# A change to a kernel

A Trainium2 kernel in Tile. Each change is traced through the code before it is run; then its result is given, and at the end why.

## The inputs

From the reference program:

~~~python
D_MODEL = 1024
BATCH = 1
SEQ = 128
DEPTH = 1
DEC_BATCH = 1
DEC_SEQ = 512
PAST_LEN = 128
GRID_W = 64
N_HEADS = 8
HEAD_DIM = 64
V_DIM = 2 * HEAD_DIM
D_ATTN = N_HEADS * 2 * HEAD_DIM
N_POOL_GROUPS = 4
POOL_WINDOWS = (2, 4, 8, 16)
D_POOL = D_MODEL // 2
POOL_GROUP_DIM = D_POOL // N_POOL_GROUPS
D_FF = 2816
CONV_W = 3
ROPE_BASE = 10000.0
Q_BLOCK = 128
EPS = 1e-6
D_IN = D_POOL + 3 * D_ATTN + 2 * D_MODEL
kernel_name = "hybrid_pool_diffattn_prefix_dit_step"
_drawn_inputs = setup_inputs
def setup_inputs(seed: int = 0) -> dict:
    key = jax.random.key(seed)
    ks = jax.random.split(key, 26)
    nrm = jax.random.normal
    f32 = jnp.float32
    return {
        "x_prompt": nrm(ks[0], (BATCH, SEQ, D_MODEL), f32),
        "x_sample": nrm(ks[1], (DEC_BATCH, DEC_SEQ, D_MODEL), f32),
        "cache_k": nrm(ks[2], (DEC_BATCH, DEPTH, PAST_LEN, N_HEADS, 2, HEAD_DIM), f32),
        "cache_v": nrm(ks[3], (DEC_BATCH, DEPTH, PAST_LEN, N_HEADS, V_DIM), f32),
        "c": nrm(ks[4], (DEC_BATCH, D_MODEL), f32),
        "c_ctx": nrm(ks[5], (D_MODEL,), f32),
        "w_ada": nrm(ks[6], (DEPTH, D_MODEL, 6 * D_MODEL), f32) * D_MODEL ** -0.5,
        "b_ada": nrm(ks[7], (DEPTH, 6 * D_MODEL), f32) * 0.01,
        "w_in": nrm(ks[8], (DEPTH, D_MODEL, D_IN), f32) * D_MODEL ** -0.5,
        "w_pool": nrm(ks[9], (DEPTH, N_POOL_GROUPS, POOL_GROUP_DIM, POOL_GROUP_DIM), f32) * POOL_GROUP_DIM ** -0.5,
        "pool_scale": 1.0 + 0.1 * nrm(ks[10], (DEPTH, D_POOL), f32),
        "w_proj_a": nrm(ks[11], (DEPTH, D_POOL, D_MODEL), f32) * D_POOL ** -0.5,
        "w_proj_b": nrm(ks[12], (DEPTH, D_ATTN, D_MODEL), f32) * D_ATTN ** -0.5,
        "w_out": nrm(ks[13], (DEPTH, D_MODEL, D_MODEL), f32) * D_MODEL ** -0.5,
        "lam_q1": nrm(ks[14], (DEPTH, HEAD_DIM), f32) * 0.1,
        "lam_k1": nrm(ks[15], (DEPTH, HEAD_DIM), f32) * 0.1,
        "lam_q2": nrm(ks[16], (DEPTH, HEAD_DIM), f32) * 0.1,
        "lam_k2": nrm(ks[17], (DEPTH, HEAD_DIM), f32) * 0.1,
        "subln_w": 1.0 + 0.1 * nrm(ks[18], (DEPTH, V_DIM), f32),
        "norm1_w": 1.0 + 0.1 * nrm(ks[19], (DEPTH, D_MODEL), f32),
        "norm2_w": 1.0 + 0.1 * nrm(ks[20], (DEPTH, D_MODEL), f32),
        "w_ffn_in": nrm(ks[21], (DEPTH, D_MODEL, 2 * D_FF), f32) * D_MODEL ** -0.5,
        "ffn_conv_w": nrm(ks[22], (DEPTH, CONV_W, D_FF), f32) * CONV_W ** -0.5,
        "ffn_conv_b": nrm(ks[23], (DEPTH, D_FF), f32) * 0.01,
        "w_ffn_out": nrm(ks[24], (DEPTH, D_FF, D_MODEL), f32) * D_FF ** -0.5,
        "final_norm_w": 1.0 + 0.1 * nrm(ks[25], (D_MODEL,), f32),
    }
def setup_inputs(seed=0):
    import zlib
    import numpy as np
    out = dict(_drawn_inputs(seed))
    spreads = {}
    factors = {'b_ada': 3.771,
     'lam_q1': 200.0,
     'ffn_conv_b': 8.0,
     'cache_k': 3.519,
     'cache_v': 3.011,
     'lam_q2': 5.131}
    for name, (base, spread) in spreads.items():
        noise = np.random.default_rng([zlib.crc32(name.encode()), seed]).standard_normal(out[name].shape)
        drawn = base * np.exp(spread * noise) if base else spread * noise
        out[name] = __import__('jax').numpy.asarray(drawn.astype(out[name].dtype))
    for name, factor in factors.items():
        out[name] = (out[name] * factor).astype(out[name].dtype)
    return out
~~~

## The kernel

This version passes the check below. Parts that the changes do not touch are left out, as marked.

~~~python
import math
from contextlib import ExitStack
import numpy as np
import concourse.bass as bass
import concourse.tile as tile
from concourse import mybir
from concourse._compat import with_exitstack
from concourse.masks import make_identity
F32 = mybir.dt.float32
F32R = mybir.dt.float32r
AF = mybir.ActivationFunctionType
ALU = mybir.AluOpType
AX = mybir.AxisListType
PSUM = bass.MemoryType.PSUM
P = 128
D = 1024
KD = D // P
LAT = 512
PRO = 128
TOK = LAT + PRO
HALF = TOK // 2
NT = TOK // P
NH = 8
HD = 64
NG = 4
FF = 2816
NF = FF // P
GRID_W = 64
EPS = 1e-6
LAM_INIT = 0.8 - 0.6 * math.exp(-0.3 * 0)
COL_U, COL_Q, COL_K, COL_V, COL_G = 0, 512, 1536, 2560, 3584
V_C, V_CC, V_N1, V_N2, V_PS, V_CW, V_CB, V_SUB, V_END = 0, 8, 16, 24, 32, 36, 102, 124, 125
# ... lines 33 to 52 left out
    pick = np.zeros((40, NH, P), np.float32)
# ... lines 54 to 58 left out
def trunk_kernel(ctx: ExitStack, tc: tile.TileContext, a: dict, o: list):
# ... lines 60 to 69 left out
    w_pa, w_pb, w_out = a["w_proj_a"][0], a["w_proj_b"][0], a["w_out"][0]
    w_fi, w_fo = a["w_ffn_in"][0], a["w_ffn_out"][0]
# ... lines 72 to 74 left out
    def y_rows(t):
        return y_sample[t * P:(t + 1) * P, :] if t < 4 else y_prompt
    const = ctx.enter_context(tc.tile_pool(name="const", bufs=1))
    wpool = ctx.enter_context(tc.tile_pool(name="wpool", bufs=4))
    res = ctx.enter_context(tc.tile_pool(name="res", bufs=1))
# ... lines 80 to 84 left out
        return psS.tile([P, 2, 512], F32, tag="S", name=name)
    def bankP(name):
        return psP.tile([P, 2, 512], F32, tag="P", name=name)
    def bank2(name):
        turn[0] += 1
        return bankP(name) if turn[0] % 3 == 0 else bankS(name)
    def bank1(name):
        return psB.tile([P, 512], F32, tag="B", name=name)
    def f(ap):
        return ap.bitcast(F32)
    def two(ap):
        return ap.rearrange("p (b n) -> p b n", b=2)
    def wload(src, shape, name, eng=nc.vector):
# ... lines 98 to 100 left out
        nc.sync.dma_start(rv.rearrange("p (a b) -> p a b", a=shape[0]), src)
        hi = wpool.tile([P, 1024], F32R, tag="whi", name=f"whi_{name}")
        lo = wpool.tile([P, 1024], F32R, tag="wlo", name=f"wlo_{name}")
        nc.scalar.copy(hi[:, :n], rv)
        eng.tensor_tensor(lo[:, :n], rv, f(hi[:, :n]), ALU.subtract)
        return (hi[:, :n].rearrange("p (a b) -> p a b", a=shape[0]),
                lo[:, :n].rearrange("p (a b) -> p a b", a=shape[0]))
    def wcols(w, c0, ncol, k0, nk, name, eng=nc.vector):
# ... lines 109 to 142 stand in the diff
    vcol = const.tile([P, V_END], F32, tag="vcol", name="vcol")
    sc = const.tile([P, 2, KD], F32, tag="silu", name="silu")
    cst = const.tile([P, KD, 4], F32R, tag="cst", name="cst")
    rcp = const.tile([P, NG, 2, 8], F32, tag="rcp", name="rcp")
    neglam = const.tile([P, 1], F32, tag="neglam", name="neglam")
    sub8 = const.tile([P, 1], F32, tag="sub8", name="sub8")
    modc = {n: const.tile([P, KD, 2], F32, tag=n, name=n) for n in ("sc1", "sh1", "sc2", "sh2")}
    hT = [res.tile([P, KD, TOK], F32R, tag=f"r{i}", name=f"hT{i}") for i in range(2)]
# ... lines 151 to 155 left out
    def put(which, ps, js):
        if which in ("sh1", "sh2"):
            put_shift(modc[which], ps, js)
        else:
            put_scale(modc[which], V_N1 if which == "sc1" else V_N2, ps, js)
    def ada_acc(pool, col, hf, name):
        c0 = col + hf * 512
        acc = pool.tile([P, 2, 512], F32, tag="acc", name=f"acc_{name}{hf}", bufs=2)
        nc.gpsimd.memset(acc, 0.0)
        for c in range(2):
            nc.sync.dma_start(acc[0:1, c, :], b_ada[:, c0:c0 + 512])
        for u in range(4):
            raw = wpool.tile([P, 2, 512], F32, tag="raw", name=f"raw_{name}{hf}{u}", bufs=3)
            nc.sync.dma_start(raw, w_ada[2 * u * P:(2 * u + 2) * P, c0:c0 + 512].rearrange("(k p) n -> p k n", p=P))
            for ki in range(2):
                for c in range(2):
# ... lines 172 to 194 stand in the diff
        nc.vector.reciprocal(r, r)
        return r
    with tc.tile_pool(name="boot", bufs=1, reuse_waits="tile") as boot:
        chunks = [("sh1", 0, 0), ("sc1", D, 0), ("sh1", 0, 1), ("sc1", D, 1)]
        NATIVE = {("sh1", 0): (0, 1, 2, 3)}
        POOLED = {}
        BOOT = "x0 x1 01 x2 01 x3 01 x4 01 11 v 0 11 11 11 1 21"
        vc_ = boot.tile([16, P], F32, tag="vc", name="vc")
        vr = boot.tile([V_END - 16, P], F32, tag="vr", name="vr")
# ... lines 204 to 206 left out
        for t in range(NT):
            xn.append(boot.tile([P, D], F32, tag="xn", name=f"xn{t}", bufs=NT))
# ... lines 209 to 230 left out
            hi = wpool.tile([P, 4, 256], F32R, tag="whi", name=f"whi_qk{i}")
            lo = wpool.tile([P, 4, 256], F32R, tag="wlo", name=f"wlo_qk{i}")
# ... lines 233 to 235 left out
        for which, col, hf in chunks:
            arow[which, hf] = boot.tile([5, 512], F32, tag="rows", name=f"rows_{which}{hf}", bufs=4)
# ... lines 238 to 258 left out
        def x_norm(t):
            junk = boot.tile([P, D], F32, tag="junk", name=f"junk{t}")
            ss = boot.tile([P, 1], F32, tag="ss", name=f"ss{t}", bufs=NT)
            nc.scalar.activation(junk, xn[t], AF.Square, accum_out=ss)
            rr = rstd_of(boot, ss, f"n1_{t}")
            nc.vector.tensor_scalar(xn[t], xn[t], rr, None, ALU.mult)
        def x_turn(t):
            pt = bankS(f"pt{t}")
            for j in range(KD):
                tr(pt[:, j // 4, (j % 4) * P:(j % 4 + 1) * P], xn[t][:, j * P:(j + 1) * P])
# ... lines 269 to 275 stand in the diff
            rows = arow[which, hf]
            ps = bank1(f"ps_{which}{hf}")
            native, pooled = NATIVE.get((which, hf), ()), POOLED.get((which, hf), ())
            parts = {}
            for u in range(4):
                raw = araw[which, hf, u]
                if u in native:
                    parts[u] = ((cck, raw),)
                    continue
                if hf:
                    wh, wl = [boot.tile([P, 2, 512], F32R, tag=t, name=f"{t}_{which}{hf}{u}", bufs=n)
                              for t, n in (("xn", NT), ("araw", 16))]
                else:
                    wh, wl = [wpool.tile([P, 2, 512], F32R, tag=t, name=f"{t}_{which}{hf}{u}") for t in ("whi", "wlo")]
# ... lines 290 to 292 left out
            order = [u for u in range(4) if u not in pooled] + [u for u in pooled]
# ... lines 294 to 312 left out
        def run(gen, n=9):
# ... lines 314 to 318 left out
        pinned[0] = True
# ... lines 320 to 326 left out
        pinned[0] = False
# ... lines 328 to 346 left out
    hp_ = hctx.enter_context(tc.tile_pool(name="hp", bufs=1, reuse_waits="tile", side="right"))
    PADW = 8 + LAT + 16 + PRO + 8
    U = {}
    onecol = hp_.tile([P, 79], F32R, tag="onecol", name="onecol")
    nc.vector.tensor_scalar(onecol, ident[:, 0:1].to_broadcast([P, 79]), 0.0, None, ALU.mult)
    nc.vector.tensor_copy(onecol[:, 39:40], one)
    ssq = hp_.tile([40, HALF], F32, tag="ssq", name="ssq")
# ... lines 354 to 364 stand in the diff
        CK, CV = {}, {}
        def cache_load(kind, i):
            src, dst, n = {"ck": (cache_k, CK, 2), "cv": (cache_v, CV, 1)}[kind]
            dst[i] = att.tile([P, 256], F32, tag=kind, name=f"{kind}{i}", bufs=n)
            nc.sync.dma_start(dst[i], src[:, i * 256:(i + 1) * 256])
        def load_attention():
            nc.sync.dma_start(cos, a["k_cos"])
# ... lines 372 to 386 left out
        def rope(ps, name, scale):
# ... lines 388 to 391 left out
            nc.vector.stream_shuffle(sh, y, SHUF)
            nc.gpsimd.tensor_tensor(y, y, cos, ALU.mult)
            nc.vector.tensor_tensor(sh, sh, sin, ALU.mult)
            nc.vector.tensor_tensor(y, y, sh, ALU.add)
            return y_
        def q_load(h):
# ... lines 398 to 411 stand in the diff
                ps = bank(f"psq{h}")
                yield from proj_steps(ps, w, hT)
            y = rope(ps, f"q{h}", 0.125)
            qd = [att.tile([P, TOK], F32R, tag=f"qd{m}", name=f"qd{m}_{h}") for m in range(2)]
            ql = att.tile([P, TOK], F32R, tag="ql", name=f"ql{h}")
            for r, o, t in MAPS(qd):
                nc.scalar.copy(t[r], y[r])
                nc.vector.tensor_tensor(ql[r], y[r], f(t[r]), ALU.subtract)
                nc.gpsimd.tensor_copy(t[o], f(t[r]))
            Q[h] = qd, ql
        def MAPS(pair):
            lo, hi = slice(0, HD), slice(HD, P)
            return (lo, hi, pair[0]), (hi, lo, pair[1])
        def k_tiles(h):
            K[h] = [hp_.tile([P, KEYS], F32R, tag=f"ks{m}", name=f"ks{m}_{h}", bufs=2) for m in range(2)]
# ... lines 427 to 442 left out
                nk = att.tile([P, P], F32, tag="nk", name=f"nk{h}", bufs=1)
# ... lines 444 to 451 left out
        def k_part(h, ps=None):
            if ps is None:
                w = weights("k", h)
                ps = bankP(f"psk{h}")
                yield from proj_steps(ps, w, hT)
            y = rope(ps, f"k{h}", 1.0)
            k_split(h, y, slice(P, KEYS))
            Y[h] = y
        def v_load(hp):
            return [wcols(w_in, COL_V + hp * 256, 256, 4 * i, 4, f"v{hp}{i}") for i in range(2)]
        def v_part(hp):
            w = weights("v", hp)
            c0 = hp * 256
            vp = [[att.tile([P, n, 256], F32R, tag=f"v{i}{j}", name=f"v{i}{j}_{hp}", bufs=1)
                   for j, n in enumerate((1, 2, 2, 1))] for i in range(2)]
            V[hp] = [[x[0][:, 0, :], x[1][:, 0, :], x[1][:, 1, :], x[2][:, 0, :], x[2][:, 1, :], x[3][:, 0, :]]
                     for x in vp]
            nc.scalar.copy(vp[0][0][:, 0, :], CV[hp])
            nc.vector.tensor_tensor(vp[1][0][:, 0, :], CV[hp], f(vp[0][0][:, 0, :]), ALU.subtract)
            for j, ts in enumerate(((0, 1), (2, 3), (4,))):
                pair = bank1(f"psv{hp}{j}").rearrange("p (t n) -> p t n", t=2)
                for t in ts:
                    for k in range(KD):
                        wh, wl = w[k // 4]
# ... lines 476 to 483 stand in the diff
                    nc.scalar.copy(nv, ps[:, 0, :])
# ... lines 485 to 490 stand in the diff
            mm(out, qd[m][:, q0:q0 + P], k[:, k0:k0 + n], True, False)
            mm(out, ql[r, q0:q0 + P], k[r, k0:k0 + n], False, True)
        def attend(h, t, m):
            name = f"{h}{t}"
            if m == 0:
                Z[h, t] = [att.tile([P, 2], F32, tag=x, name=f"{x}_{name}", bufs=4) for x in ("z", "nm")]
# ... lines 497 to 506 left out
            for i, s, n, bufs in maps:
                nc.vector.tensor_reduce(nm[:, i:i + 1], s, AX.XY, ALU.max, negate=True)
                p = att.tile([P, n], F32, tag=f"p{i}{n}", name=f"p{i}_{name}", bufs=bufs)
                nc.scalar.activation(p.rearrange("p (b n) -> p b n", b=s.shape[1]), s, AF.Exp,
                                     bias=nm[:, i:i + 1], accum_out=z[:, i:i + 1])
# ... lines 512 to 564 left out
        def u_part(g):
            w = weights("u", g)
            ps = bankP(f"psu{g}")
            yield from proj_steps(ps, w, hT)
            u = hp_.tile([P, PADW], F32, tag=("ks0", "ks1", "u2", "u3")[g], name=f"u{g}", bufs=2 if g < 2 else 1)
            nc.gpsimd.memset(u, 0.0)
            nc.scalar.copy(u[:, 8:8 + HALF], ps[:, 0, :HALF])
            nc.scalar.copy(u[:, 8 + HALF:8 + LAT], ps[:, 1, :LAT - HALF])
            nc.scalar.copy(u[:, 24 + LAT:24 + LAT + PRO], ps[:, 1, LAT - HALF:HALF])
            U[g] = u
        def u_pool(g):
# ... lines 576 to 578 left out
            for i in range(g + 1):
                s2 = att.tile([P, PADW], F32, tag="rsh", name=f"s{g}{i}")
                eng.tensor_tensor(s2[:, :n - step], s[:, :n - step], s[:, step:n], ALU.add)
                s, n, step = s2, n - step, step * 2
# ... lines 583 to 595 left out
        Q, K, V, Y, Z, A, TT, PO, SQ = {}, {}, {}, {}, {}, {}, {}, {}, {}
# ... lines 597 to 599 left out
        need += [("u", g) for g in range(NG)]
        loads = {"q": q_load, "k": k_load, "v": v_load, "u": u_load}
        W = {}
        def weights(kind, i):
            n = need.index((kind, i))
            for st in need[n:n + 2]:
# ... lines 606 to 658 stand in the diff
        k_tiles(0)
        between(-1, bankP)
        each(q_part(0, qk0[0]))
# ... lines 662 to 706 stand in the diff
        mrg = mctx.enter_context(tc.tile_pool(name="mrg", bufs=1, reuse_waits="tile"))
        on = [mrg.tile([P, NH, TOK], F32R, tag=f"on{i}", name=f"on{i}") for i in range(2)]
        mix = [mrg.tile([P, NG, TOK], F32R, tag=f"mix{i}", name=f"mix{i}") for i in range(2)]
        tmp = mctx.enter_context(tc.tile_pool(name="mtmp", bufs=4, reuse_waits="tile"))
        G = {}
        def gate_load(j, i):
            return wcols(w_in, COL_G + i * D + j * P, P, 0, KD, f"g{i}{j}")
        def gate_proj(j, i):
            ps = bank2(f"ps_g{i}{j}")
            proj(ps, gate_load(j, i), hT, KD)
            G[j, i] = ps
        def gate_sig(j, i):
            s = tmp.tile([P, TOK], F32, tag="t1", name=f"sg{i}{j}")
            nc.scalar.activation(two(s), G[j, i][:, :, :HALF], AF.Sigmoid)
            return s
        with tc.tile_pool(name="pmix", bufs=1, reuse_waits="tile") as pmx:
            praw = wpool.tile([P, 1024], F32, tag="raw", name="pick_raw", bufs=3)
            nc.sync.dma_start(praw[:40, :], a["k_pick"])
            pick_ = wpool.tile([P, 1024], F32R, tag="whi", name="pick")
            nc.scalar.copy(pick_[:40, :], praw[:40, :])
            pick = pick_[:40, :].rearrange("p (h j) -> p h j", h=NH)
            rh = pmx.tile([40, HALF], F32R, tag="rh", name="rh")
            rl = pmx.tile([40, HALF], F32R, tag="rl", name="rl")
            def head_scales():
                rr = ssq
                nc.scalar.activation(rr, ssq, AF.Sqrt, bias=eps[:40], scale=1.0 / P)
                nc.vector.reciprocal(rr, rr)
                nc.scalar.copy(rh, rr)
                nc.vector.tensor_tensor(rl, rr, f(rh), ALU.subtract)
            def head_norm(h):
                y = pmx.tile([P, TOK], F32, tag="t0", name=f"on32_{h}", bufs=2)
                for b in range(2):
# ... lines 739 to 760 stand in the diff
                    bs = slice(b * HALF, (b + 1) * HALF)
                    pm = bank1(f"pm{g}{b}")[:, :HALF]
                    mm3(pm, wh[:, g, :], wl[:, g, :], ah[:, 0, bs], al[:, 0, bs], True, True)
                    nc.scalar.activation(mix[0][:, g, bs], pm, AF.Copy, scale=ps_)
# ... lines 765 to 824 stand in the diff
        woB = [wo.tile([P, 3, D], F32R, tag=f"woB{i}", name=f"woB{i}") for i in range(2)]
        def wo_of(i, k):
            return woA[i][:, k, :] if k < 5 else woB[i][:, k - 5, :]
        for k in range(KD):
            raw = wpool.tile([P, 1024], F32, tag="raw", name=f"raw_wo{k}", bufs=3)
# ... lines 830 to 858 stand in the diff
                    if j % 2:
# ... lines 860 to 867 stand in the diff
    nc.gpsimd.dma_start(fw, a["final_norm_w"].unsqueeze(0).broadcast_to([P, D]))
    GRP = 11
    def gate2():
# ... lines 871 to 886 stand in the diff
        nc.scalar.copy(two(av), pa[:, :, :HALF])
        nc.scalar.activation(two(cv), pa[:, :, :HALF], AF.Identity, bias=vcol[:, V_CB + i:V_CB + i + 1], scale=w[1])
        for s0, s1 in ((0, LAT), (LAT, TOK)):
            nc.vector.scalar_tensor_tensor(cv[:, s0 + 1:s1], av[:, s0:s1 - 1], w[0], cv[:, s0 + 1:s1],
                                           ALU.mult, ALU.add)
            nc.vector.scalar_tensor_tensor(cv[:, s0:s1 - 1], av[:, s0 + 1:s1], w[2], cv[:, s0:s1 - 1],
                                           ALU.mult, ALU.add)
        nc.scalar.activation(cv, cv, AF.Silu)
# ... lines 895 to 913 stand in the diff
        gB = [ffn.tile([P, GRP - 8, TOK], F32R, tag=f"gB{i}", name=f"gB{g}{i}", bufs=1) for i in range(2)]
        def g_of(i, j):
            return gA[i][:, j, :] if j < 8 else gB[i][:, j - 8, :]
        for j in range(GRP):
            ffn_tile(g * GRP + j, g_of(0, j), g_of(1, j))
            next(later, None)
# ... lines 920 to 928 stand in the diff
            blocks = [[u] for u in units]
            if last:
                blocks = blocks[:-3] + [units[-3:]]
            hs = slice(hf * 512, hf * 512 + 512)
            for blk in blocks:
                w = {}
                for u, n in blk:
                    wh, wl = wcols(w_fo, hf * 512, 512, g * GRP + u, n, f"fo{g}{hf}{u}")
                    for j in range(n):
# ... lines 938 to 953 stand in the diff
_OUTS = [(1, PRO, D), (1, LAT, D), (1, 1, PRO, NH, 2, HD), (1, 1, PRO, NH, P)]
def kernel(**inputs):
    import concourse.bacc as _bacc
    from concourse.bass_utils import run_bass_kernel_spmd as _run
    nc = _bacc.Bacc("TRN2", target_bir_lowering=False, num_devices=1)
    arrays, args = {}, {}
# ... lines 960 to 969 left out
~~~

## The check

Each version is built for the chip and then run in the instruction-level simulator with its race detector on. The run must end, and the outputs must be finite and agree with the reference within bounds. A version can fail by a data race, a semaphore race, a deadlock, NaN or inf, wrong values, a read of memory that it has not written, or a refusal by the build. The simulator fills memory that was never written with NaN and refuses most reads of bytes that still belong to an earlier tile. Tile gives a tile its slot at its first write; tiles of one tag take their slots in the order in which the code first writes them, while other ready work may be reordered; a deadlock over slots is found when the kernel is built.

## Change 1, to the kernel above

~~~diff
--- before.py
+++ after.py
@@ -109,34 +109,42 @@
         src = w[k0 * P:(k0 + nk) * P, c0:c0 + ncol].rearrange("(k p) n -> p k n", p=P)
         return wload(src, (nk, ncol), name, eng)
     pinned = [False]
-    clock = [0.0]
-    def pin(ins, cols):
+    def pin(ins):
         if pinned[0]:
             tc.keep_in_program_order(ins)
-            clock[0] += cols / 2400
     def mm(out, s, m, start, stop):
-        pin(nc.tensor.matmul(out, s, m, start=start, stop=stop), m.shape[-1])
+        pin(nc.tensor.matmul(out, s, m, start=start, stop=stop))
     def tr(out, x):
-        pin(nc.tensor.transpose(out, x, ident), 2 * P)
+        pin(nc.tensor.transpose(out, x, ident))
     def mm3(out, sh, sl, mh, ml, start, stop):
         mm(out, sh, mh, start, False)
         mm(out, sh, ml, False, False)
         mm(out, sl, mh, False, stop)
-    def proj(ps, w, act, nk, c0=0, halves=((0, 1),)):
+    def proj(ps, w, act, nk, c0=0, halves=(0, 1)):
         (wh, wl), (ah, al) = w, act
-        for bs in halves:
-            for k in range(nk):
-                for i, (s, m) in enumerate(((wh, ah), (wh, al), (wl, ah))):
-                    for b in bs:
-                        nc.tensor.matmul(ps[:, b, :HALF], s[:, k, c0:c0 + P],
-                                         m[:, k, b * HALF:(b + 1) * HALF],
-                                         start=k == 0 and i == 0, stop=k == nk - 1 and i == 2)
+        for k in range(nk):
+            for i, (s, m) in enumerate(((wh, ah), (wh, al), (wl, ah))):
+                for b in halves:
+                    mm(ps[:, b, :HALF], s[:, k, c0:c0 + P], m[:, k, b * HALF:(b + 1) * HALF],
+                       k == 0 and i == 0, k == nk - 1 and i == 2)
+    def proj_steps(ps, w, act):
+        (wh, wl), (ah, al) = w, act
+        for k in range(KD):
+            for i, (x, m) in enumerate(((wh, ah), (wh, al), (wl, ah))):
+                for b in range(2):
+                    mm(ps[:, b, :HALF], x[:, k, :], m[:, k, b * HALF:(b + 1) * HALF],
+                       k == 0 and i == 0, k == KD - 1 and i == 2)
+            if k < KD - 1:
+                yield
     ident = const.tile([P, P], F32, tag="ident", name="ident")
     make_identity(nc, ident)
     eps = const.tile([P, 1], F32, tag="eps", name="eps")
     nc.vector.memset(eps, EPS)
     one = const.tile([P, 1], F32, tag="one", name="one")
     nc.vector.memset(one, 1.0)
+    onerow = const.tile([P, 15], F32R, tag="onerow", name="onerow")
+    nc.vector.tensor_scalar(onerow, ident[:, 0:1].to_broadcast([P, 15]), 0.0, None, ALU.mult)
+    nc.vector.tensor_copy(onerow[:, 7:8], one)
     ones = const.tile([P, P], F32R, tag="ones", name="ones")
     nc.vector.tensor_copy(ones, one.to_broadcast([P, P]))
     sel5 = const.tile([5, 2], F32, tag="sel5", name="sel5")
@@ -172,23 +180,38 @@
                     nc.vector.scalar_tensor_tensor(acc[:, c, :], raw[:, ki, :], sc[:, c, 2 * u + ki:2 * u + ki + 1],
                                                    acc[:, c, :], ALU.mult, ALU.add)
             yield acc
-    def acc_cols(acc, which, hf):
-        pc = bank1(f"pc_{which}{hf}")
-        for j in range(4):
-            for c in range(2):
-                nc.tensor.matmul(pc[:, 2 * j + c:2 * j + c + 1], acc[:, c, j * P:(j + 1) * P], one[:, 0:1],
-                                 start=True, stop=True)
-        put(which, pc[:, :8].rearrange("p (j c) -> p j c", c=2), slice(hf * 4, hf * 4 + 4))
-    def acc_bcast(acc, dst, hf, name):
-        hi = wpool.tile([P, 2, 512], F32R, tag="whi", name=f"bh_{name}{hf}")
-        lo = wpool.tile([P, 2, 512], F32R, tag="wlo", name=f"bl_{name}{hf}")
+    def acc_split(acc, name):
+        hi = wpool.tile([P, 2, 512], F32R, tag="whi", name=f"bh_{name}")
+        lo = wpool.tile([P, 2, 512], F32R, tag="wlo", name=f"bl_{name}")
         nc.scalar.copy(hi, acc)
         nc.vector.tensor_tensor(lo, acc, f(hi), ALU.subtract)
+        return hi, lo
+    def acc_rows(acc, i, ps):
+        for n, x in enumerate(acc_split(acc, f"n2{i}")):
+            for c in range(2):
+                r = 2 * i + c
+                mm(ps[:8, :], onerow[:, 7 - r:15 - r], x[:, c, :], i + n + c == 0, i + n + c == 5)
+    def rows_cols(pool, ps):
+        rows = pool.tile([8, 512], F32, tag="n2rows", name="n2rows", bufs=1)
+        nc.vector.tensor_copy(rows, ps[:8, :])
+        yield
+        yield
+        pc = bank1("pc_n2")
+        for j in range(4):
+            pin(nc.tensor.transpose(pc[:, j * 8:(j + 1) * 8], rows[:, j * P:(j + 1) * P], ident[:8, :8]))
+        cols = pc[:, :32].rearrange("p (j w h c) -> p w h j c", w=2, h=2, c=2)
+        for w, which in enumerate(("sh2", "sc2")):
+            for hf in range(2):
+                put(which, cols[:, w, hf], slice(hf * 4, hf * 4 + 4))
+    def acc_bcast(acc, dst, cols, name):
+        hi, lo = acc_split(acc, name)
         for c in range(2):
-            pb = bank1(f"pb_{name}{hf}{c}")
-            nc.tensor.matmul(pb, ones, hi[:, c, :], start=True, stop=False)
-            nc.tensor.matmul(pb, ones, lo[:, c, :], start=False, stop=True)
-            nc.scalar.copy(dst[c][:, hf * 512:(hf + 1) * 512], pb)
+            pb = bank1(f"pb_{name}{c}")
+            mm(pb, ones, hi[:, c, :], True, False)
+            mm(pb, ones, lo[:, c, :], False, True)
+            nc.scalar.copy(dst[c][:, cols], pb)
+            if c == 0:
+                yield
     def rstd_of(pool, ss, name, n=1):
         r = pool.tile([P, n], F32, tag="rstd", name=f"rstd_{name}", bufs=4)
         nc.scalar.activation(r, ss, AF.Sqrt, bias=eps, scale=1.0 / D)
@@ -269,7 +292,7 @@
             nc.scalar.copy(xT[:, :, t * P:(t + 1) * P], pt.rearrange("p b (j n) -> p (b j) n", j=4))
         def vectors():
             pv2 = bank1("pv2")
-            pin(nc.tensor.transpose(pv2[:, :V_END - 16], vr, ident[:V_END - 16, :V_END - 16]), 0)
+            pin(nc.tensor.transpose(pv2[:, :V_END - 16], vr, ident[:V_END - 16, :V_END - 16]))
             nc.vector.tensor_copy(vcol[:, 16:], pv2[:, :V_END - 16])
             nc.vector.tensor_scalar(sub8, vcol[:, V_SUB:V_SUB + 1], 1.0 - LAM_INIT, None, ALU.mult)
         def ada_sum(which, hf):
@@ -354,11 +377,15 @@
     SHUF = [i ^ 16 for i in range(32)]
     KEYS = P + TOK
     PBUFS = 7
-    L_S, L_T, L_P, L_K = 3.0, 3.6, 2.2, 8.0
-    SPAN = 25.0, 30.2, 30.4, 29.0
-    FIRST = "S00 S01 x S10 S11 S20 S21 S30 S31 S40"
-    REST = "S00 S01 x T0 S10 P0 S11 T1 S20 P1 S21 T2 S30 P2 S31 S40"
-    END = "x m0 m1 T0 T1 P0 m2 T2 P1 P2 m3"
+    MIX = "u0 13g n0 1g n1 2g m0 u1 2g n2 2g n3 2g m1 u2 2g n4 1g n5 2g m2 u3 2g n6 2g n7 2g m3 9g"
+    PHASES = (
+        "4b 7p S00 S01 p 3b x b S10 2b S11 S20 4b S21 S30 2b S31 S40 4b",
+        "S00 3p S01 2p x 3p T0 S10 3p P0 S11 T1 3p S20 p P1 S21 p T2 S30 2p P2 S31 p S40 5p",
+        *("S00 3b S01 3p x 2p T0 2p S10 p 2b P0 S11 T1 3b S20 P1 S21 b T2 3b S30 2b P2 S31 2b S40 4b",
+          "S00 3p S01 2p x 2p T0 p S10 p P0 S11 p T1 2p S20 2p P1 S21 T2 2p S30 P2 S31 2p S40 6p") * 2,
+        "S00 3b S01 3p x 2p T0 2p S10 p 2b P0 S11 T1 3b S20 P1 S21 b T2 3b S30 2b P2 S31 2b S40 4b",
+        "S00 3p S01 2p x 2p T0 p S10 p P0 S11 T1 3p S20 p P1 S21 p T2 2p S30 P2 S31 p S40 2p",
+        "p x m0 m1 p T0 3p T1 P0 m2 T2 2p P1 p P2 5p m3")
     with tc.tile_pool(name="att", bufs=2, reuse_waits="tile") as att:
         cos = hp_.tile([P, LAT], F32, tag="u2", name="cos")
         sin = hp_.tile([P, LAT], F32, tag="u3", name="sin")
@@ -398,14 +425,6 @@
             return wcols(w_in, COL_Q + h * P, P, 0, KD, f"q{h}", nc.gpsimd)
         def k_load(h):
             return wcols(w_in, COL_K + h * P, P, 0, KD, f"k{h}", nc.gpsimd)
-        def proj_steps(ps, w, act):
-            (wh, wl), (ah, al) = w, act
-            for k in range(KD):
-                for i, (x, m) in enumerate(((wh, ah), (wh, al), (wl, ah))):
-                    for b in range(2):
-                        mm(ps[:, b, :HALF], x[:, k, :], m[:, k, b * HALF:(b + 1) * HALF],
-                           k == 0 and i == 0, k == KD - 1 and i == 2)
-                yield
         def q_part(h, ps=None, bank=bankP):
             if ps is None:
                 w = weights("q", h)
@@ -476,8 +495,8 @@
                         hh = hT[0][:, k, t * P:(t + 1) * P]
                         hl = hT[1][:, k, t * P:(t + 1) * P]
                         mm3(pair[:, t % 2, :], hh, hl, wh[:, k % 4, :], wl[:, k % 4, :], k == 0, k == KD - 1)
-                        if k % 2:
-                            yield t in (1, 3) and k == KD - 1
+                        if k % 2 and (t, k) != (ts[-1], KD - 1):
+                            yield
                 ps, vh, vl = pair[:, :len(ts), :], vp[0][j + 1], vp[1][j + 1]
                 if j == 2:
                     nv = att.tile([P, 256], F32, tag="nk", name=f"nv{hp}", bufs=1)
@@ -485,6 +504,8 @@
                     nc.gpsimd.dma_start(ncv[:, c0:c0 + 256], nv)
                 nc.scalar.copy(vh, ps)
                 nc.vector.tensor_tensor(vl, ps, f(vh), ALU.subtract)
+                if j < 2:
+                    yield True
         def scores(out, h, m, q0, k0, n):
             qd, ql = Q[h]
             r, _, k = MAPS(K[h])[m]
@@ -606,53 +627,29 @@
                 if st not in W:
                     W[st] = loads[st[0]](st[1])
             return W[kind, i]
-        fillers, done, free = {"P": [], "B": []}, [0], {}
-        def fill(which="PB"):
-            for b in which:
-                if not fillers[b] or clock[0] < free.get(b, 0):
-                    continue
-                end = next(fillers[b][0], fillers)
-                if end is fillers:
-                    fillers[b].pop(0)
-                if end:
-                    free[b] = clock[0] + L_P
-                if end is fillers:
-                    return fill(which)
-                done[0] += 1
-                return True
-            return False
-        def await_(t):
-            while clock[0] < t:
-                if not fill():
-                    clock[0] += 0.1
         def each(gen):
             for _ in gen:
                 pass
-        slots = [0.0, 0.0]
+        queue = {"p": [], "b": []}
+        def project(b, n):
+            while n:
+                gen = queue[b][0]
+                if next(gen, gen) is gen:
+                    queue[b].pop(0)
+                n -= 1
         def step(h, op):
-            kind, i = op[0], int(op[1:] or 0)
-            if kind in "ST":
-                await_(slots.pop(0))
-            if kind == "S":
-                if i == 0:
-                    await_(free.get(("K", h), 0))
+            kind, i = op[0], int(op[1:] or 0) if op[0] in "STPm" else 0
+            if op[-1] in queue:
+                project(op[-1], int(op[:-1] or 1))
+            elif kind == "S":
                 attend(h, i // 10, i % 10)
-                slots.append(clock[0] + L_S)
             elif kind == "T":
                 turned(h - 1, i)
-                slots.append(clock[0] + L_T)
-                free["T", i] = clock[0] + L_T
             elif kind == "P":
-                await_(free["T", i])
                 values(h - 1, i)
             elif kind == "x":
-                await_(slots.pop(0))
                 between(h)
-                slots.append(clock[0] + L_T)
-            elif kind == "m":
-                while i not in U:
-                    if not fill("P"):
-                        clock[0] += 0.1
+            else:
                 u_pool(i)
         weights("q", 1)
         load_attention()
@@ -662,45 +659,23 @@
         each(k_part(0, qk0[1]))
         each(q_part(1, None, bankS))
         pinned[0] = True
-        def k_timed(h):
-            yield from k_part(h)
-            free["K", h] = clock[0] + L_K
-        def finish(which):
-            while fillers[which]:
-                if not fill(which):
-                    clock[0] += 0.1
         def line_up(h):
             if h == NH - 1:
-                fillers["P"] += [u_part(g) for g in range(NG)]
-                return 32
+                queue["p"] += [u_part(g) for g in range(NG)]
+                return
             k_tiles(h + 1)
             if h < NH - 2:
                 cache_load("cv" if h % 2 else "ck", h // 2 + 1)
-            fillers["P"].append(k_timed(h + 1))
-            if h % 2:
-                fillers["P"] = [q_part(h + 1)] + fillers["P"] + ([q_part(h + 2)] if h + 2 < NH else [])
-                return 24
-            fillers["B"].append(v_part(h // 2))
-            return 28
-        clock[0] = 0.0
-        free["P"], free["K", 0] = 2.0, L_K
-        for h in range(NH):
-            span = SPAN[0 if h == 0 else 3 if h == NH - 1 else 2 - h % 2]
-            line_up(h)
-            ops = (REST if h else FIRST).split()
-            count = sum(op[0] != "P" for op in ops)
-            start, n = clock[0], 0
-            for op in ops:
+            if h % 2 == 0:
+                queue["p"].append(k_part(h + 1))
+                queue["b"].append(v_part(h // 2))
+            else:
+                queue["p"] += [q_part(h + 1), k_part(h + 1)] + ([q_part(h + 2)] if h + 2 < NH else [])
+        for h, ops in enumerate(PHASES):
+            if h < NH:
+                line_up(h)
+            for op in ops.split():
                 step(h, op)
-                n += op[0] != "P"
-                while clock[0] < start + span * n / count and fill():
-                    pass
-            if h < NH - 1:
-                finish("P")
-                finish("B")
-        for op in END.split():
-            step(NH, op)
-        finish("P")
         pinned[0] = False
         between(NH + 1)
     with ExitStack() as mctx:
@@ -739,22 +714,20 @@
                     bs = slice(b * HALF, (b + 1) * HALF)
                     pr = bank1(f"pr{h}{b}")
                     for i, s in enumerate((rh, rl)):
-                        nc.tensor.matmul(pr[:, :HALF], pick[32 * b:32 * b + NH, h, :], s[32 * b:32 * b + NH, :],
-                                         start=i == 0, stop=i == 1)
+                        mm(pr[:, :HALF], pick[32 * b:32 * b + NH, h, :], s[32 * b:32 * b + NH, :], i == 0, i == 1)
                     nc.vector.scalar_tensor_tensor(y[:, bs], oraw[:, h, bs], sub8, pr[:, :HALF],
                                                    ALU.mult, ALU.mult)
                 nc.scalar.copy(on[0][:, h, :], y)
-                nc.vector.tensor_tensor(on[1][:, h, :], y, f(on[0][:, h, :]), ALU.subtract)
+                (nc.gpsimd if h % 2 else nc.vector).tensor_tensor(on[1][:, h, :], y, f(on[0][:, h, :]), ALU.subtract)
             def u_split(g):
                 ph = pmx.tile([P, 1, TOK], F32R, tag="t5", name=f"ph{g}", bufs=1)
                 pl = pmx.tile([P, 1, TOK], F32R, tag="t6", name=f"plo{g}", bufs=1)
                 for o0, n, base in ((0, LAT, 8), (LAT, PRO, 24 + LAT)):
                     uv = U[g][:, base:base + n]
                     nc.scalar.copy(ph[:, 0, o0:o0 + n], uv)
-                    nc.vector.tensor_tensor(pl[:, 0, o0:o0 + n], uv, f(ph[:, 0, o0:o0 + n]), ALU.subtract)
+                    nc.gpsimd.tensor_tensor(pl[:, 0, o0:o0 + n], uv, f(ph[:, 0, o0:o0 + n]), ALU.subtract)
                 U[g] = ph, pl
             def u_mix(g):
-                u_split(g)
                 (wh, wl), (ah, al) = wp, U[g]
                 ps_ = vcol[:, V_PS + g:V_PS + g + 1]
                 for b in range(2):
@@ -765,60 +738,99 @@
                     nc.vector.scalar_tensor_tensor(mix[1][:, g, bs], pm, ps_, f(mix[0][:, g, bs]),
                                                    ALU.mult, ALU.subtract)
             wp = wload(w_pool.rearrange("g c e -> c g e"), (NG, P), "wp")
+            def gates():
+                for j in range(2):
+                    for i in range(2):
+                        ps = bank2(f"ps_g{i}{j}")
+                        yield from proj_steps(ps, gate_load(j, i), hT)
+                        G[j, i] = ps
+                        sig[j, i] = gate_sig(j, i)
+                        yield
+            sig = {}
             head_scales()
-            for g in range(NG):
-                u_mix(g)
-                for h in range(2 * g, 2 * g + 2):
-                    head_norm(h)
-            sig = {}
-            for j, i in ((0, 0), (0, 1), (1, 0)):
-                gate_proj(j, i)
-            for j, i in ((0, 0), (0, 1)):
-                sig[j, i] = gate_sig(j, i)
+            gate = gates()
+            pinned[0] = True
+            for op in MIX.split():
+                if op[-1] == "g":
+                    for _ in range(int(op[:-1])):
+                        next(gate, None)
+                elif op[0] == "u":
+                    u_split(int(op[1]))
+                elif op[0] == "m":
+                    u_mix(int(op[1]))
+                else:
+                    head_norm(int(op[1]))
+            pinned[0] = False
         hctx.close()
         res2 = ctx.enter_context(tc.tile_pool(name="res2", bufs=1, reuse_waits="tile", side="right"))
         actx = ExitStack()
         accp = actx.enter_context(tc.tile_pool(name="accp", bufs=2, reuse_waits="tile", side="right"))
         mg = [(res, res2)[i].tile([P, KD, TOK], F32R, tag=f"r{2 + i}", name=f"mg{i}") for i in range(2)]
         def ada_later():
+            ps = None
             for which, col in (("sh2", 3 * D), ("sc2", 4 * D), ("g1", 2 * D)):
                 for hf in range(2):
                     for acc in ada_acc(accp, col, hf, which):
                         yield
                     if which == "g1":
-                        g1acc.append(acc)
+                        yield from acc_bcast(acc, [acc[:, c, :] for c in range(2)], slice(0, 512), f"g1{hf}")
+                        g1.append(acc)
                     else:
-                        acc_cols(acc, which, hf)
-        g1acc = []
+                        if ps is None:
+                            ps = bank1("ps_n2")
+                        acc_rows(acc, 2 * (which == "sc2") + hf, ps)
+                if which == "sc2":
+                    yield from rows_cols(accp, ps)
+        g1 = []
         later = ada_later()
         wpa = None
+        pinned[0] = True
         for j in range(KD):
+            def more(n):
+                for _ in range(n if j else 0):
+                    next(later, None)
             ga, gb = sig[j, 0], sig[j, 1]
+            wpb = wcols(w_pb, j * P, P, 0, KD, f"pb{j}")
+            pb = bank2(f"psyb{j}")
+            proj(pb, wpb, on, KD)
+            nc.vector.tensor_tensor(two(gb), two(gb), pb[:, :, :HALF], ALU.mult)
+            more(1)
             if j % 2 == 0:
                 wpa = wcols(w_pa, j * P, 256, 0, NG, f"pa{j}")
             pa = bank2(f"psya{j}")
             proj(pa, wpa, mix, NG, c0=(j % 2) * P)
             nc.vector.tensor_tensor(two(ga), two(ga), pa[:, :, :HALF], ALU.mult)
-            wpb = wcols(w_pb, j * P, P, 0, KD, f"pb{j}")
-            pb = bank2(f"psyb{j}")
-            proj(pb, wpb, on, KD)
-            if j + 1 < KD:
-                gate_proj(j + 1, 1)
-                sig[j + 1, 0], sig[j + 1, 1] = gate_sig(j + 1, 0), gate_sig(j + 1, 1)
+            more(1)
             if j + 2 < KD:
                 gate_proj(j + 2, 0)
-            nc.vector.tensor_tensor(two(gb), two(gb), pb[:, :, :HALF], ALU.mult)
+                more(1)
+                gate_proj(j + 2, 1)
             nc.vector.tensor_tensor(ga, ga, gb, ALU.add)
             nc.scalar.copy(mg[0][:, j, :], ga)
             nc.vector.tensor_tensor(mg[1][:, j, :], ga, f(mg[0][:, j, :]), ALU.subtract)
-            for _ in range(3 if j < KD - 1 else 4):
-                next(later, None)
+            if j + 2 < KD:
+                sig[j + 2, 0], sig[j + 2, 1] = gate_sig(j + 2, 0), gate_sig(j + 2, 1)
+                more(2)
     h2 = mg
     tail = ctx.enter_context(tc.tile_pool(name="tail", bufs=1, reuse_waits="tile"))
     x2 = [tail.tile([P, D], F32, tag=f"x2_{t}", name=f"x2_{t}") for t in range(NT)]
     g2 = [tail.tile([P, D], F32, tag=f"g2_{c}", name=f"g2_{c}") for c in range(2)]
+    def ffn_half(i, u):
+        w = wcols(w_fi, u * FF + i * P, P, 0, KD, f"f{'au'[u]}{i}")
+        ps = bank2(f"pf{'au'[u]}{i}")
+        proj(ps, w, h2, KD, halves=(0,))
+        return ps, w
+    def ffn_proj(i, u):
+        if (i, u) in early or i < 2:
+            ps, w = early.get((i, u)) or ffn_half(i, u)
+            proj(ps, w, h2, KD, halves=(1,))
+            return ps
+        w = wcols(w_fi, u * FF + i * P, P, 0, KD, f"f{'au'[u]}{i}")
+        ps = bank2(f"pf{'au'[u]}{i}")
+        proj(ps, w, h2, KD)
+        return ps
+    early = {}
     with tc.tile_pool(name="wo", bufs=1, reuse_waits="tile") as wo:
-        g1 = [wo.tile([P, D], F32, tag=f"g1_{c}", name=f"g1_{c}") for c in range(2)]
         for t in range(NT):
             nc.sync.dma_start(x2[t], x_rows(t))
         woA = [res.tile([P, 5, D], F32R, tag=f"r{i}", name=f"woA{i}") for i in range(2)]
@@ -830,29 +842,32 @@
             nc.sync.dma_start(raw, w_out[k * P:(k + 1) * P, :])
             nc.scalar.copy(wo_of(0, k), raw)
             nc.vector.tensor_tensor(wo_of(1, k), raw, f(wo_of(0, k)), ALU.subtract)
-        for hf in range(2):
-            acc_bcast(g1acc[hf], g1, hf, "g1")
-        for t in range(NT):
-            c = 0 if t < 4 else 1
+        Y2 = {}
+        def out_steps(t):
             ts = slice(t * P, (t + 1) * P)
             ps = bank2(f"pso{t}")
             for k in range(KD):
                 for i, (s, m) in enumerate(((0, 0), (0, 1), (1, 0))):
                     for b in range(2):
-                        nc.tensor.matmul(ps[:, b, :], mg[s][:, k, ts], wo_of(m, k)[:, b * 512:(b + 1) * 512],
-                                         start=k == 0 and i == 0, stop=k == KD - 1 and i == 2)
-            y = wo.tile([P, D], F32, tag="y", name=f"y{t}", bufs=2)
-            nc.vector.tensor_tensor(two(y), ps, two(g1[c]), ALU.mult)
+                        mm(ps[:, b, :], mg[s][:, k, ts], wo_of(m, k)[:, b * 512:(b + 1) * 512],
+                           k == 0 and i == 0, k == KD - 1 and i == 2)
+                if k % 2 and k < KD - 1:
+                    yield
+            y = Y2[t] = wo.tile([P, D], F32, tag="y", name=f"y{t}", bufs=2)
+            for b in range(2):
+                nc.vector.tensor_tensor(y[:, b * 512:(b + 1) * 512], ps[:, b, :], g1[b][:, t // 4, :], ALU.mult)
             nc.vector.tensor_tensor(x2[t], x2[t], y, ALU.add)
             ss = wo.tile([P, 1], F32, tag="ss", name=f"ss2_{t}", bufs=4)
             nc.scalar.activation(y, x2[t], AF.Square, accum_out=ss)
             r = rstd_of(wo, ss, f"n2_{t}")
             nc.vector.tensor_scalar(y, x2[t], r, None, ALU.mult)
+        def modulate(t):
+            c, ts, y = t // 4, slice(t * P, (t + 1) * P), Y2[t]
             h32 = wo.tile([P, KD, P], F32, tag="h32", name=f"h32_{t}", bufs=1)
             for q in range(2):
                 pt = bank1(f"pt2_{t}{q}")
                 for j in range(4):
-                    nc.tensor.transpose(pt[:, j * P:(j + 1) * P], y[:, (4 * q + j) * P:(4 * q + j + 1) * P], ident)
+                    tr(pt[:, j * P:(j + 1) * P], y[:, (4 * q + j) * P:(4 * q + j + 1) * P])
                 for j in range(4):
                     kk = 4 * q + j
                     src, s_, b_ = pt[:, j * P:(j + 1) * P], modc["sc2"][:, kk, c:c + 1], modc["sh2"][:, kk, c:c + 1]
@@ -860,8 +875,26 @@
                         nc.scalar.activation(h32[:, kk, :], src, AF.Identity, bias=b_, scale=s_)
                     else:
                         nc.vector.tensor_scalar(h32[:, kk, :], src, s_, b_, ALU.mult, ALU.add)
-            nc.scalar.copy(h2[0][:, :, ts], h32)
-            nc.vector.tensor_tensor(h2[1][:, :, ts], h32, f(h2[0][:, :, ts]), ALU.subtract)
+            n = KD if t < NT - 1 else KD // 2
+            for k in range(0, KD, n):
+                ks = slice(k, k + n)
+                nc.scalar.copy(h2[0][:, ks, ts], h32[:, ks, :])
+                nc.vector.tensor_tensor(h2[1][:, ks, ts], h32[:, ks, :], f(h2[0][:, ks, ts]), ALU.subtract)
+        pinned[0] = True
+        first = [out_steps(t) for t in range(2)]
+        for n in (2, 9):
+            for g in first:
+                for _ in range(n):
+                    next(g, None)
+        for t in range(2, NT):
+            for n, _ in enumerate(out_steps(t)):
+                if n == 2 or t == 2 and n == 1:
+                    modulate(t - 1 if n == 2 else 0)
+        for n, (i, u) in enumerate(((0, 0), (0, 1), (1, 0))):
+            if n == 2:
+                modulate(NT - 1)
+            early[i, u] = ffn_half(i, u)
+        pinned[0] = False
     actx.close()
     ffn = ctx.enter_context(tc.tile_pool(name="ffn", bufs=2, reuse_waits="tile"))
     fw = ffn.tile([P, D], F32, tag="fw", name="fw", bufs=1)
@@ -871,16 +904,10 @@
         for hf in range(2):
             for acc in ada_acc(ffn, 5 * D, hf, "g2"):
                 yield
-            acc_bcast(acc, g2, hf, "g2")
+            yield from acc_bcast(acc, g2, slice(hf * 512, hf * 512 + 512), f"g2{hf}")
         yield
     def ffn_tile(i, gh, gl):
-        wa = wcols(w_fi, i * P, P, 0, KD, f"fa{i}")
-        pa = bank2(f"pfa{i}")
-        order = ((0,), (1,)) if i < 2 else ((0, 1),)
-        proj(pa, wa, h2, KD, halves=order)
-        wu = wcols(w_fi, FF + i * P, P, 0, KD, f"fu{i}")
-        pu = bank2(f"pfu{i}")
-        proj(pu, wu, h2, KD, halves=order)
+        pa, pu = (ffn_proj(i, u) for u in range(2))
         av = ffn.tile([P, TOK], F32, tag="av", name=f"av{i}", bufs=1)
         cv = ffn.tile([P, TOK], F32, tag="cv", name=f"cv{i}")
         w = [vcol[:, V_CW + j * NF + i:V_CW + j * NF + i + 1] for j in range(3)]
@@ -895,19 +922,33 @@
         nc.vector.tensor_tensor(two(cv), two(cv), pu[:, :, :HALF], ALU.mult)
         nc.scalar.copy(gh, cv)
         nc.vector.tensor_tensor(gl, cv, f(gh), ALU.subtract)
-    sqs = ffn.tile([P, NT, 2], F32, tag="sqs", name="sqs", bufs=1)
-    def square(t, hf):
-        hs = slice(hf * 512, hf * 512 + 512)
-        y = ffn.tile([P, 512], F32, tag="yr", name=f"sq3_{t}{hf}")
-        nc.scalar.activation(y, x2[t][:, hs], AF.Square, accum_out=sqs[:, t, hf:hf + 1])
-    def finish(t):
-        ss = ffn.tile([P, 1], F32, tag="ss", name=f"ss3_{t}", bufs=4)
-        nc.vector.tensor_tensor(ss, sqs[:, t, 0:1], sqs[:, t, 1:2], ALU.add)
-        r = rstd_of(ffn, ss, f"n3_{t}")
-        for hf in range(2):
-            hs = slice(hf * 512, hf * 512 + 512)
-            nc.vector.scalar_tensor_tensor(x2[t][:, hs], x2[t][:, hs], r, fw[:, hs], ALU.mult, ALU.mult)
-            nc.sync.dma_start(y_rows(t)[:, hs], x2[t][:, hs])
+    sqs = ffn.tile([P, NT, 4], F32, tag="sqs", name="sqs", bufs=1)
+    def square(t, cs, n):
+        y = ffn.tile([P, 512], F32, tag="yr", name=f"sq3_{t}{n}")
+        nc.scalar.activation(y[:, :cs.stop - cs.start], x2[t][:, cs], AF.Square, accum_out=sqs[:, t, n:n + 1])
+    def finish(t, pieces):
+        zs, c0 = [], 512
+        for n, ps in enumerate(pieces):
+            cs = slice(c0, c0 + ps.shape[-1])
+            c0 = cs.stop
+            y = ffn.tile([P, 512], F32, tag="yr", name=f"yr11{t}{n}")[:, :ps.shape[-1]]
+            nc.vector.tensor_tensor(y, ps, g2[t // 4][:, cs], ALU.mult)
+            nc.vector.tensor_tensor(x2[t][:, cs], x2[t][:, cs], y, ALU.add)
+            square(t, cs, 1 + n)
+            nc.vector.tensor_tensor(y, x2[t][:, cs], fw[:, cs], ALU.mult)
+            zs.append((y, cs))
+            if n < len(pieces) - 1:
+                nc.vector.tensor_tensor(sqs[:, t, 0:1], sqs[:, t, 0:1], sqs[:, t, 1 + n:2 + n], ALU.add)
+        n = len(pieces)
+        nc.vector.tensor_scalar(sqs[:, t, 0:1], sqs[:, t, 0:1], 1.0 / D, EPS, ALU.mult, ALU.add)
+        r = ffn.tile([P, 1], F32, tag="rstd", name=f"rstd_n3_{t}", bufs=4)
+        nc.scalar.activation(r, sqs[:, t, n:n + 1], AF.Sqrt, bias=sqs[:, t, 0:1], scale=1.0 / D)
+        nc.vector.reciprocal(r, r)
+        for y, cs in zs:
+            nc.vector.tensor_scalar(x2[t][:, cs], y, r, None, ALU.mult)
+        nc.sync.dma_start(y_rows(t)[:, 512:], x2[t][:, 512:])
+        nc.scalar.activation(x2[t][:, :512], x2[t][:, :512], AF.Copy, scale=r)
+        nc.scalar.dma_start(y_rows(t)[:, :512], x2[t][:, :512])
     later = gate2()
     for g in range(NF // GRP):
         gA = [res.tile([P, 8, TOK], F32R, tag=f"r{i}", name=f"gA{g}{i}") for i in range(2)]
@@ -920,9 +961,12 @@
         for hf in range(2):
             last = g == 1 and hf == 1
             pair = [bank2(f"acc{g}{hf}{i}") for i in range(2)]
-            acc = [pair[t // 2][:, t % 2, :] for t in range(4)] + [bank1(f"acc{g}{hf}4")]
+            acc = [pair[t // 2][:, t % 2, :] for t in range(4)] + ([] if last else [bank1(f"acc{g}{hf}4")])
+            acc = [[x] for x in acc]
             if last:
-                acc[3] = bank1(f"acc{g}{hf}3")
+                acc[3] = [bank1(f"acc{g}{hf}3")]
+                end = bank2(f"acc{g}{hf}4")
+                acc.append([end[:, b, :256] for b in range(2)])
             units = [(u, min(2, GRP - u)) for u in range(0, GRP, 2)]
             if last:
                 units = [(0, 1)] + [(u, 2) for u in range(1, GRP, 2)]
@@ -938,16 +982,21 @@
                         w[u + j] = wh[:, j, :], wl[:, j, :]
                 for t in range(NT):
                     ts = slice(t * P, (t + 1) * P)
-                    for j, (wh, wl) in w.items():
-                        mm3(acc[t], g_of(0, j)[:, ts], g_of(1, j)[:, ts], wh, wl, j == 0, j == GRP - 1)
+                    for b, ps in enumerate(acc[t]):
+                        n = ps.shape[-1]
+                        for j, (wh, wl) in w.items():
+                            mm3(ps, g_of(0, j)[:, ts], g_of(1, j)[:, ts], wh[:, b * n:(b + 1) * n],
+                                wl[:, b * n:(b + 1) * n], j == 0, j == GRP - 1)
             for t in range(NT):
+                if last:
+                    finish(t, acc[t])
+                    continue
                 y = ffn.tile([P, 512], F32, tag="yr", name=f"yr{g}{hf}{t}")
-                nc.vector.tensor_tensor(y, acc[t], g2[0 if t < 4 else 1][:, hs], ALU.mult)
+                nc.vector.tensor_tensor(y, acc[t][0], g2[t // 4][:, hs], ALU.mult)
                 nc.vector.tensor_tensor(x2[t][:, hs], x2[t][:, hs], y, ALU.add)
                 if g == 1:
-                    square(t, hf)
-                if last:
-                    finish(t)
+                    square(t, hs, 0)
+                    nc.gpsimd.tensor_tensor(x2[t][:, hs], x2[t][:, hs], fw[:, hs], ALU.mult)
 _INS = ["x_prompt", "x_sample", "cache_k", "cache_v", "c", "c_ctx", "w_ada", "b_ada", "w_in", "w_pool",
         "pool_scale", "w_proj_a", "w_proj_b", "w_out", "lam_q1", "lam_k1", "lam_q2", "lam_k2", "subln_w",
         "norm1_w", "norm2_w", "w_ffn_in", "ffn_conv_w", "ffn_conv_b", "w_ffn_out", "final_norm_w"]
~~~

### Trace

1. The hunks in order.
 - `pin`, `mm`, `tr`, `proj`: the clock goes, `proj` uses `mm`, and `proj_steps` moves up and yields 7 times. `onerow` is new in const.
 - `acc_rows`, `rows_cols` and `acc_bcast` replace the old ada helpers. They touch B banks and tags `whi`, `wlo` and `n2rows`.
 - `PHASES` and `queue` replace the timed fillers. `v_part` yields differently.
 - `MIX` orders `u_split`, `u_mix`, `head_norm` and `gates`.
 - The merge loop is reordered, and `g1` now lives in accp's `acc` tag.
 - The output projection is split into `out_steps` and `modulate`, with `early` FFN halves.
 - The last FFN pass uses `end` with two 256-column pieces, and a new `finish` uses tag `yr`, `sqs` and `fw`.

2. `queue` counts. Does `queue[b][0]` ever index an empty list? `k_part`, `q_part` and `u_part` take 8 calls each (7 yields, then the end). `v_part` takes 8 + 8 + 4 = 20. Phase 0 has 7+1 = 8 p and 4+3+1+2+4+2+4 = 20 b. Phase 1 has 3+2+3+3+3+1+1+2+1+5 = 24 p for three generators. Phase 2 has 3+2+2+1 = 8 p and 3+2+3+1+3+2+2+4 = 20 b. Phase 3 has 3+2+2+1+1+1+2+2+2+2+6 = 24 p. Phase 7 has 19 p and the last string 13, together 32 for four `u_part`. Before `m2` there are 19+1+1+3 = 23 calls by the tokens `p`, `p`, `3p`, which looks one short of 24.

3. Correction of that last count. Phase 7's tokens are 3,2,2,1,1,3,1,1,2,1,2 = 19. The final string's tokens are `p`, `p`, `3p`, `2p`, `p`, `5p` = 13, and `m2` stands after the `3p`: 19+5 = 24. `u2` is therefore done exactly there. There are nine phases for h = 0..8. The counts match.

4. `acc_rows`. Is each row's sum put in one row, with one start? The one sits at index 7. The slice `7 - r:15 - r` puts it at column r, for r = 2i+c in 0..7. `i + n + c == 0` holds once (i=n=c=0) and `== 5` once (3,1,1), so one group spans 16 matmuls in bank `ps_n2`. The Trainium skill's PSUM page says a first flag clears bits over the whole bank and quadrant. Other B tiles lie in other banks, because live tiles never share one, so the sum survives. Columns j*8 + 4w + 2hf + c match the `(j w h c)` rearrangement.

5. `later` calls. `ada_acc` yields 4 times. In all there are 16 + 2 + 8 + 2 = 28 yields before the end: sh2 8, sc2 8, rows 2, g1 8, broadcasts 2. The first figure must be summed plainly: 8+8+2+8+2 = 28, so 29 calls finish. The loop supplies 0 for j=0, 5 each for j=1..5, and 2 each for j=6,7: 25+4 = 29. It finishes on the last call, so both `g1.append(acc)` happen.

6. `g1` storage. `acc_bcast` writes `acc[:, c, :]` after `acc_split` has read all of `acc`, and Tile tracks that write-after-read. The two g1 accumulators hold the two `acc` slots with nothing of that tag after them in accp. `g1[b][:, t // 4, :]` picks half b and condition 0 for t<4, 1 for t=4.

7. Space in the merge stretch, in bytes: res 61440, wpool 45056 (taking `wload`'s raw tile as the 3-slot `raw` tag), res2 20480, accp 8192+2048, mrg 61440, tmp 10240. The sum is 208896. Against the page's about 208 KiB that leaves about 3,900. The printed const tiles make about 2312, `onerow`'s 60 among them. The printed lines fit.

8. `gates` and `MIX`. Each gate needs 7 yields plus one after the sigmoid, so 33 calls finish all four. The `g` tokens give 13+1+2+2+2+2+2+1+2+2+2+2+9 = 42. `t1` has 4 slots for four sigmoids. `gpsimd` operands in `u_split` and `head_norm` are SBUF only, which is legal since GpSimd cannot touch PSUM.

9. `early`. Three `bank2` tiles stay open, two S and one P over any three turns if S has two slots (that line is left out). Three `whi` and `wlo` pairs of four stay open, and the fourth serves (1,1). `modulate(NT - 1)` uses `bank1`, a separate tag. Half 0 of h2 ends at token 320, which `modulate` for t ≤ 2 has written.

10. `finish` and tag `yr`. The pool is `tile_pool(name="ffn", bufs=2, ...)` and no `yr` tile passes its own `bufs`, so the tag has two slots. Per piece the code makes `yr11{t}{n}` and, inside `square`, `sq3_{t}{1+n}`, both of tag `yr`. How long does the first live? `nc.vector.tensor_tensor(y, x2[t][:, cs], fw[:, cs], ALU.mult)` refills it, `zs.append((y, cs))` keeps it, and its last read is `nc.vector.tensor_scalar(x2[t][:, cs], y, r, None, ALU.mult)` after the pieces loop.

11. t=0, one piece: y takes slot A and the square tile slot B, which frees after its activation. r depends on that activation, then y's last read frees A. For t=1, y takes B and the square tile waits for A, which t=0 frees without needing t=1. t=1..3 close this way.

12. t=4: `acc.append([end[:, b, :256] for b in range(2)])` gives two pieces. Piece 0: `yr1140` takes one slot, and `sq3_41` takes the other and frees. Piece 1: `yr1141` takes that freed slot. Then `square(t, cs, 2)` first writes `sq3_42`, which needs a third slot. `yr1140` is held until the `tensor_scalar` with r. r is computed by `nc.scalar.activation(r, sqs[:, t, n:n + 1], ...)` with n=2, so it reads `sqs[:, 4, 2:3]`, which only the `accum_out` of that same blocked square writes. The last read of `yr1141` also comes only after r. Reordering of ready work cannot break this: every slot release depends on the blocked instruction. Nothing printed raises the count of slots.

13. Weighing. Steps 2 to 9 yield no printed fault. Step 12 is a closed cycle independent of schedule, and a slot deadlock is found when the kernel is built. The forecast is a deadlock over `yr` at t=4 of the final pass.

Verdict before the run: it deadlocks (chance of passing: 4 in 100).

### Result

The version deadlocked.

~~~text
DeadlockException: Deadlock detected!
Tile sq3_42_10267 (needed by I-10268, InstActivation from kernel.py::928) is waiting for a slot of tag 'yr' of pool 'ffn' (bufs=2); all of that tag's slots are held by yr1140_10257, yr1141_10264.
If the tiles on a line above must be live at the same time, raise bufs= for their tag or give some of them another tag.
  line 1015, in kernel: with tile.TileContext(nc, schedule_with_timeline_sim=True) as tc:
~~~

## Trying a fix

Step 12 found this fault. The message's waiting tile `sq3_42` and holders `yr1140` and `yr1141` fill its case of tag `yr` with bufs=2. The repair can put the square's scratch output outside that tag; `cv` has two slots, is wide enough, and has no later `ffn_tile` use.

~~~diff
--- before.py
+++ after.py
@@ -925,5 +925,5 @@
     sqs = ffn.tile([P, NT, 4], F32, tag="sqs", name="sqs", bufs=1)
     def square(t, cs, n):
-        y = ffn.tile([P, 512], F32, tag="yr", name=f"sq3_{t}{n}")
+        y = ffn.tile([P, 512], F32, tag="cv", name=f"sq3_{t}{n}")
         nc.scalar.activation(y[:, :cs.stop - cs.start], x2[t][:, cs], AF.Square, accum_out=sqs[:, t, n:n + 1])
     def finish(t, pieces):
~~~

The two `yr` slots now hold `yr1140` and `yr1141`, while each square takes a `cv` slot that frees after its activation. `cv` is already sized for 640 columns with two slots, so 512 columns add no space, and its earlier tiles end with the `gh` and `gl` writes, before the squares need them. The remaining risk is a wrong value or race elsewhere that the build deadlock hid, which weighs little. Chance of passing: 88 in 100.

The patched version passed the check.

The pass confirms that the deadlock was the whole failure; the patched version was not run on a chip. The patch cures the fault: the squares' scratch leaves tag `yr`, so two kept pieces fit in its two slots. It gives up no part of the change, though the squares now also draw on the slots that `cv` had for `ffn_tile`. Raising `bufs` for `yr` would also open the cycle, at a cost in space.

## Why change 1 failed

A tag with `bufs=2` can serve any number of tiles in turn, but a third first write waits for the release of an earlier one. If that release depends on the waiting instruction, no order can place it. The statement of the check gives the rule on slots. The earlier kernel was safe because its square scratch died at its own activation and its `y` died at the add into `x2`, so neither waited for `r`.

On a chip. The build stops while the instructions are being ordered, so no program exists and nothing reaches a chip.

The trace in hindsight. The forecast was right, and steps 10 and 12 decided it. One statement in step 2 is false: it says "19+1+1+3 = 23 calls" and "looks one short of 24". The sum is 24, as step 3 recounts. These counts hold when recomputed: 8, 24 and 20 calls per phase, 32 for `u_part`, 29 `later` calls, 42 gate calls against 33 needed, 208896 bytes and 2312 printed const bytes. Step 9 rested on the left-out line that gives the S slots, and step 7 on the raw tile in `wload`. The deadlock settled the doubt about `yr`. The patched version ran with the code of steps 4 to 9 unchanged and passed, so the values and the space of those steps hold under the check.

To carry over. When a change makes a loop keep one scratch tile per piece until a value that the last piece produces, count the tag's live tiles at the largest piece count, including short-lived scratch of the same tag, against `bufs`.
